# A change to a kernel

A Trainium2 kernel in Tile. Each change is traced through the code before it is run; then its result is given, and at the end why.

## The inputs

From the reference program:

~~~python
D_MODEL = 1024
BATCH = 1
SEQ = 256
DEPTH = 2
GRID_W = 64
CTX_LEN = 256
N_MIXERS = 2
N_A = (DEPTH + 1) // 2
N_B = DEPTH // 2
D_MIX = D_MODEL
CHUNK = 128
CM_GROUPS = 8
CM_GROUP_DIM = D_MIX // CM_GROUPS
SSM_GROUP = 16
SSM_GROUPS = D_MIX // SSM_GROUP
SSM_STATE = 64
PEER_HEADS = 8
PEER_KEYS = 128
PEER_EXPERTS = PEER_KEYS * PEER_KEYS
PEER_TOPK = 16
PEER_DKEY = 512
PEER_DHALF = PEER_DKEY // 2
PEER_BLOCK = 128
N_MOD = 6
EPS = 1e-6
kernel_name = "hybrid_gmlp_s5_peer_dit"
~~~

The reference program's inputs, by name, type and shape:

~~~text
x: float32 [1, 256, 1024]
c: float32 [1, 1024]
ctx: float32 [1, 256, 1024]
c_ctx: float32 [1024]
ada_w: float32 [2, 1024, 6144]
ada_b: float32 [2, 6144]
norm1_g: float32 [2, 1024]
norm2_g: float32 [2, 1024]
final_g: float32 [1024]
cm_w_in: float32 [1, 1024, 2048]
cm_ln_g: float32 [1, 1024]
cm_ln_b: float32 [1, 1024]
cm_w_s: float32 [1, 8, 128, 128]
cm_b_s: float32 [1, 8, 128]
cm_w_out: float32 [1, 1024, 1024]
ssm_w_in: float32 [1, 1024, 1024]
ssm_lam_re: float32 [1, 2, 64, 64]
ssm_lam_im: float32 [1, 2, 64, 64]
ssm_log_step: float32 [1, 2, 64]
ssm_b_re: float32 [1, 2, 64, 64, 16]
ssm_b_im: float32 [1, 2, 64, 64, 16]
ssm_c_re: float32 [1, 2, 64, 16, 64]
ssm_c_im: float32 [1, 2, 64, 16, 64]
ssm_d: float32 [1, 1024]
ssm_w_out: float32 [1, 1024, 2048]
peer_w_q: float32 [2, 1024, 4096]
peer_keys: float32 [2, 8, 2, 128, 256]
peer_u: float32 [2, 16384, 1024]
peer_v: float32 [2, 16384, 1024]
~~~

## The kernel

This version passes the check below. Parts that the changes do not touch are left out, as marked.

~~~python
import math
from contextlib import ExitStack
import concourse.bass as bass
import concourse.tile as tile
from concourse import mybir
from concourse._compat import with_exitstack
from concourse.masks import make_identity
F32 = mybir.dt.float32
F32R = mybir.dt.float32r
F16 = mybir.dt.float16
I32 = mybir.dt.int32
U32 = mybir.dt.uint32
# ... lines 13 to 15 left out
P = 128
D = 1024
KB = D // P
SEQ = 256
CTX = 256
T = SEQ + CTX
HEADS = 8
KEYS = 128
# ... lines 24 to 26 left out
GROUPS = 64
GC = 16
NST = 64
L = 8
NDENSE = 384
AHEAD0 = 64
WB = 2
# ... lines 34 to 39 left out
AHEAD1 = 48
M = SEQ // L
@with_exitstack
def tile_hybrid(ctx: ExitStack, tc: tile.TileContext, I, out, stop=None):
    nc = tc.nc
    cp = ctx.enter_context(tc.tile_pool(name="cp", bufs=1))
    ps = ctx.enter_context(tc.tile_pool(name="ps", bufs=1, space=bass.MemoryType.PSUM))
    dr = ctx.enter_context(tc.tile_pool(name="dr", bufs=1, space=bass.MemoryType.DRAM))
    banks = [list(range(8)), 0]
    def bank():
        b = banks[0][banks[1] % len(banks[0])]
        banks[1] += 1
        return ps.tile([P, 512], F32, name=f"bk{b}")
    def use_banks(*b):
        banks[0] = list(b)
    def load(dst, src):
        nc.sync.dma_start(dst, src)
    def pool(name, bufs=1, side=None):
        return tc.tile_pool(name=name, bufs=bufs, side=side, reuse_waits="tile")
    cT = cp.tile([P, KB, 2], F32, name="cT")
    load(cT, I["cc"].rearrange("(b p) t -> p b t", p=P))
    nc.scalar.activation(cT, cT, AF.Silu)
    ident = cp.tile([P, P], F32, name="ident")
    make_identity(nc, ident[:])
    ones = cp.tile([P, P], F32, name="ones")
    nc.vector.memset(ones, 1.0)
    XT = cp.tile([P, KB, T], F32, name="XT")
    ng = cp.tile([P, 5, KB], F32, name="ng")
    ab = cp.tile([P, 2, 48], F32, name="ab")
    load(ab, I["ada_b"])
    load(ng, I["norm_g"])
    def start(pl):
        load(XT[:, :, 0:SEQ], I["x"].rearrange("(b p) t -> p b t", p=P))
        for b in range(0, KB, 2):
            pos = pl.tile([P, 2, SEQ], F32, name="pos", bufs=2)
            load(pos, I["pos"][b * P:(b + 2) * P, :].rearrange("(b p) t -> p b t", p=P))
# ... lines 76 to 81 stand in the diff
        for a, n, s in ((A1, i, 8), (A2, 2 + i, 32)):
            if s <= f < s + 8:
                b = slice(f - s, f - s + nf)
                nc.vector.tensor_scalar(a[:, i, b], mod[:, i, f:f + nf, :], 1.0, None, op0=OP.add)
                nc.vector.tensor_tensor(a[:, i, b], a[:, i, b],
                                        ng[:, n, b].unsqueeze(2).to_broadcast([P, nf, 2]), op=OP.mult)
    def ada_pe(pa, f):
        pm = bank()
        for q in range(2):
            w = pa.tile([P, 4, 512], F32, name="adaw")
            load(w, I["ada_w0"][q * 512:(q + 1) * 512, f * 512:(f + 1) * 512].rearrange("(b p) f -> p b f", p=P))
            for b in range(4):
                nc.tensor.matmul(pm[0:2, :], cT[:, 4 * q + b, :], w[:, b, :], start=(q + b == 0), stop=(q + b == 4))
        row = pa.tile([2, 512], F32, name="adar")
        nc.scalar.copy(row, pm[0:2, :])
        pm = bank()
        for j in range(4):
            nc.tensor.transpose(pm[:, 2 * j:2 * j + 2], row[:, j * P:(j + 1) * P], ident[0:2, 0:2])
# ... lines 100 to 103 left out
    def ada_dve(pa, blocks):
        cB = pa.tile([P, 2, D], F32, name="cB", bufs=1)
        for t in range(2):
            load(cB[:, t], I["cr"][t:t + 1].to_broadcast([P, D]))
        nc.scalar.activation(cB, cB, AF.Silu)
        for i, f in blocks:
            w = pa.tile([P, D], F32, name="adat")
            r0 = f * P - (0 if i else 3 * D)
            load(w, I[f"ada_t{i}"][r0:r0 + P, :])
            for t in range(2):
                scr = pa.tile([P, D], F32, name="adas", bufs=1)
                nc.vector.scalar_tensor_tensor(scr, w, 1.0, cB[:, t], op0=OP.mult, op1=OP.mult,
                                               accum_out=mod[:, i, f, t:t + 1])
            if f % 8 == 7:
                m = mod[:, i, f - 7:f + 1, :]
                nc.vector.tensor_tensor(m, m, ab[:, i, f - 7:f + 1].unsqueeze(2).to_broadcast([P, 8, 2]), op=OP.add)
                scale_cols(i, f - 7, 8)
            yield
    def drain(g):
        for _ in g:
            pass
    SH1, G1, SH2, G2 = 0, 16, 24, 40
    PARTS = ((0, 0, SEQ), (1, SEQ, T))
# ... lines 127 to 134 left out
    def norm_add(pl, pm, b, t0, t1):
        sq = pl.tile([P, t1 - t0], F32, name="sq", bufs=2)
        nc.scalar.activation(sq, XT[:, b, t0:t1], AF.Square)
        nc.tensor.matmul(pm, ones, sq, start=(b == 0), stop=(b == KB - 1))
    def norm_end(pl, pm, n, r=None):
        v, y = (pl.tile([P, n], F32, name=f"{k}r") for k in "vy")
        if r is None:
            r = pl.tile([P, n], F32, name="rr")
        nc.vector.tensor_scalar(v, pm, 1.0 / D, EPS, op0=OP.mult, op1=OP.add)
        return rsqrt(v, r, y)
    def rstd(pl, t0, t1):
        pm = bank()[:, :t1 - t0]
        for b in range(KB):
            norm_add(pl, pm, b, t0, t1)
        return norm_end(pl, pm, t1 - t0)
    turn = [0]
    def split(hi, lo, src, dve=1, gps=1):
        turn[0] += 1
        nc.scalar.activation(hi, src, AF.Copy)
        e = nc.vector if turn[0] % (dve + gps) < dve else nc.gpsimd
        e.tensor_tensor(lo, src, hi.bitcast(F32), op=OP.subtract)
    def mm3(o, pairs):
        n = len(pairs)
        for i, ((ah, al), (bh, bl)) in enumerate(pairs):
            nc.tensor.matmul(o, ah, bh, start=(i == 0), stop=False)
            nc.tensor.matmul(o, ah, bl, start=False, stop=False)
            nc.tensor.matmul(o, al, bh, start=False, stop=(i == n - 1))
    def modulate(pl, r, i, a, sh, parts, keep=None):
        base, end = parts[0][1], parts[-1][2]
        for b in range(KB):
            u = pl.tile([P, end - base], F32, name="mu", bufs=2)
            for c, t0, t1, hh, hl in parts:
                x = u[:, t0 - base:t1 - base]
                bias = mod[:, i, sh + b, c:c + 1]
                nc.vector.scalar_tensor_tensor(x, XT[:, b, t0:t1], a[:, i, b, c:c + 1], r[:, t0 - base:t1 - base],
                                               op0=OP.mult, op1=OP.mult)
                nc.scalar.activation(hh[:, b], x, AF.Identity, bias=bias)
                nc.vector.scalar_tensor_tensor(hl[:, b], x, bias, hh[:, b].bitcast(F32), op0=OP.add, op1=OP.subtract)
                if keep is not None:
                    keep(b, c, t0, x, bias)
    def residual(src, i, b, gate, part, view=lambda x: x):
        c, c0, c1 = part
        nc.vector.scalar_tensor_tensor(view(XT[:, b, c0:c1]), src, mod[:, i, gate + b, c:c + 1],
                                       view(XT[:, b, c0:c1]), op0=OP.mult, op1=OP.add)
    def dump(ap):
        nc.sync.dma_start(out.rearrange("(b p) t -> p b t", p=P), ap)
    def gmlp(hh, hl, r, vpump, vdone, upump, mid, pump):
        n = T
        nj = n // P
        FC = 256
        nf = D // FC
        with ExitStack() as st:
            gw = st.enter_context(pool("gw", 2))
            pv = st.enter_context(pool("gm"))
            def weights(src, f, lo):
                w = gw.tile([P, KB, FC], F32, name="gww")
                load(w, src[:, f * FC:(f + 1) * FC].rearrange("(b p) f -> p b f", p=P))
                wh = gw.tile([P, KB, FC], F32R, name="gwh")
                wl = gw.tile([P, KB, FC], F32R, name="gwl")
# ... lines 194 to 204 left out
            def u_chunk(f):
                wh, wl = weights(I["cm_w_in"], f, (0, 1))
                for j in range(2):
                    pm = bank()
                    js = slice(j * P, (j + 1) * P)
# ... lines 210 to 235 left out
            for f in range(nf, 2 * nf):
                wh, wl = weights(I["cm_w_in"], f, (1, 2))
                for j in range(nj):
                    pm = bank()
                    js = slice(j * P, (j + 1) * P)
# ... lines 241 to 257 left out
            pg = st.enter_context(pool("gu"))
# ... lines 259 to 263 left out
            pn = ps.tile([P, 512], F32, name="bk7")
            for f in range(nf):
                wh, wl = weights(I["cm_w_out"], f, (1, 2))
                for j in range(2):
                    pm = bank()
                    js = slice(j * P, (j + 1) * P)
                    mm3(pm, [((wh[:, b, js], wl[:, b, js]), (uh[:, b], ul[:, b])) for b in range(KB)])
                    for part in PARTS:
                        residual(pm[:, part[1]:part[2]], 0, 2 * f + j, G1, part)
                    norm_add(pg, pn, 2 * f + j, 0, T)
                pump(3)
            norm_end(pg, pn, T, r)
    i128 = cp.tile([P, KEYS], F32, name="i128")
    nc.gpsimd.iota(i128, pattern=[[1, KEYS]], base=0, channel_multiplier=0,
                   allow_small_or_imprecise_dtypes=True)
    i16 = i128[:, 0:TOPK]
    iot = cp.tile([P, KEYS, 4], F16, name="iot")
    nc.vector.tensor_copy(iot, i128.unsqueeze(2).to_broadcast([P, KEYS, 4]))
# ... lines 282 to 287 left out
    def route(pr, S, gates, ids, kk, big={}):
# ... lines 289 to 292 left out
        for g in range(2):
            sv = pr.tile([P, HH, 2, TOPK], F32, name="sv")
            si = pr.tile([P, HH, 2, TOPK], U32, name="si")
            for h in range(HH):
                for k in range(2):
                    scr = pr.tile([P, KEYS], F32, name="scr")
# ... lines 299 to 319 left out
                nc.vector.tensor_tensor(oh, pf.unsqueeze(3).to_broadcast(full),
                                        i16[:, None, None, :].to_broadcast(full), op=OP.is_equal)
                nc.gpsimd.tensor_tensor(oh, oh, sf[:, :, half, :].unsqueeze(2).to_broadcast(full), op=OP.mult)
                nc.vector.tensor_reduce(kk[half][:, HH * g:HH * g + HH], oh, axis=AX.X, op=OP.add)
                yield 2.5
        if ids is not None:
            nc.vector.scalar_tensor_tensor(ids, kk[0], float(KEYS), kk[1], op0=OP.mult, op1=OP.add)
        te = pr.tile(m3, F32, name="te")
        nc.vector.tensor_tensor(te, tv, tv[:, :, 0:1].to_broadcast(m3), op=OP.subtract)
        nc.scalar.activation(te, te, AF.Exp)
        sm = pr.tile([P, HEADS], F32, name="sm")
        nc.vector.tensor_reduce(sm, te, axis=AX.X, op=OP.add)
# ... lines 332 to 348 stand in the diff
                wl = pw.tile([P, D], F32R, name="wql")
                split(wh, wl, w, *lo)
                for e in range(2):
# ... lines 352 to 361 stand in the diff
                    nc.tensor.transpose(pm[:, d * P:(d + 1) * P], wt[:, (4 * e + d) * P:(4 * e + d + 1) * P], ident)
                nc.scalar.copy(W[:, 4 * e:4 * e + 4, :], pm.rearrange("p (d m) -> p d m", d=4))
            nc.scalar.dma_start(wp_d[i][hk // 4][:, :, hk % 4 * KEYS:(hk % 4 + 1) * KEYS], W)
            yield
    def scores(i, pieces, S, done=lambda q: None, lo=(1, 2)):
        with pool(f"sc{i}", 2, side="right") as pw:
            for q in range(8):
                w = pw.tile([P, KB, 256], F32, name="wpi")
                load(w, wp_d[i][q // 2][:, :, (q % 2) * 256:(q % 2 + 1) * 256])
                wh = pw.tile([P, KB, 256], F32R, name="wph")
                wl = pw.tile([P, KB, 256], F32R, name="wpl")
                for b in range(0, KB, 2):
                    split(wh[:, b:b + 2], wl[:, b:b + 2], w[:, b:b + 2], *lo)
                for (hh, hl), s in zip(pieces, S):
                    pm = bank()
                    mm3(pm[:, :256], [((hh[:, b], hl[:, b]), (wh[:, b], wl[:, b])) for b in range(KB)])
                    nc.scalar.copy(s[:, q].rearrange("p k m -> p (k m)"), pm[:, :256])
                done(q)
    def add_back(i, acc, a0, m, p0=0):
        c = int(a0 >= SEQ)
        for q in range(2):
            pm = bank()
            for b in range(4):
                nc.tensor.transpose(pm[:, b * P:b * P + m], acc[p0:p0 + m, (4 * q + b) * P:(4 * q + b + 1) * P],
                                    ident[p0:p0 + m, p0:p0 + m])
            for b in range(4):
                residual(pm[:, b * P:b * P + m], i, 4 * q + b, G2, (c, a0, a0 + m))
    def gather_units(pg, i, hn, gates, ids, nh, finish, step=2):
        acc = pg.tile([P, D], F32, name="acc")
        dots = pg.tile([P, HEADS, TOPK], F32, name="dots")
        wts = pg.tile([P, HEADS, TOPK], F32, name="wts")
        def rows(table, h, k):
            r = pg.tile([P, D], F32, name="row", bufs=ROWS)
            tc.keep_in_program_order(nc.gpsimd.indirect_dma_start(
                out=r[:], out_offset=None, in_=I[f"peer_{table}{i}"],
                in_offset=bass.IndirectOffsetOnAxis(ap=ids[:, h, k:k + 1], axis=0)))
            return r
        for h in range(nh + 1):
            if h < nh:
                for k in range(TOPK):
                    r = rows("u", h, k)
                    scr = pg.tile([P, D], F16, name="gscr")
# ... lines 404 to 407 left out
                nc.scalar.activation(wts[:, h], dots[:, h], AF.Gelu_apprx_tanh)
# ... lines 409 to 424 left out
    def gate_units(pg, i, gates, kk, nt, g0, second):
        R = 4
        tr = pg.tile([P, 3, P], F32, name="jT", bufs=1)
        pm = bank()
# ... lines 429 to 434 left out
        gs = pg.tile([P, P], F32, name="gs", bufs=1)
# ... lines 436 to 471 left out
    def dense(pd, back_pool, i, n, hh, hl, ahead, keep, abanks, vbanks, during, between, pump,
              dve=(0, 1), vdve=(1, 1)):
        nb = (n + P - 1) // P
# ... lines 475 to 498 left out
        def back(k1):
# ... lines 500 to 515 left out
            wh = pb.tile([P, n], F32R, name="wh", bufs=WB + 1)
            wl = pb.tile([P, n], F32R, name="wl", bufs=WB + 1)
            split(wh, wl, w, 1, 0)
            first, last = k1 == 0, k1 == KEYS - 1
            for q in range(2):
# ... lines 521 to 523 left out
                for t in range(nb):
                    js = slice(t * P, min(n, (t + 1) * P))
# ... lines 526 to 553 left out
    def cmul(pool, orr, oi, ar, ai, br, bi, shape):
        t1 = pool.tile([P] + shape, F32, name=f"cm1_{shape[0]}")
        t2 = pool.tile([P] + shape, F32, name=f"cm2_{shape[0]}")
        nc.vector.tensor_tensor(t1, ar, br, op=OP.mult)
        nc.vector.tensor_tensor(t2, ai, bi, op=OP.mult)
        t3 = pool.tile([P] + shape, F32, name=f"cm3_{shape[0]}")
        t4 = pool.tile([P] + shape, F32, name=f"cm4_{shape[0]}")
        nc.vector.tensor_tensor(t3, ar, bi, op=OP.mult)
        nc.vector.tensor_tensor(t4, ai, br, op=OP.mult)
        nc.vector.tensor_sub(orr, t1, t2)
        nc.vector.tensor_add(oi, t3, t4)
    G = GROUPS
    bt_d = dr.tile([P, 2, G, P], F32, name="bt_d")
# ... lines 567 to 570 left out
    def s5_setup(pp, sm):
# ... lines 572 to 612 left out
        t1 = sm.tile([P, G], F32, name="dt1")
# ... lines 614 to 639 left out
    def s5_units(pw, cf, PB, PC, bdgs):
        sh = [P, 4, L, GC]
        def powers(o, src, pw_, sign):
            xr, xi = (src[:, r].unsqueeze(2).to_broadcast(sh) for r in range(2))
            yr, yi = (pw_[:, r].rearrange("p s g -> p g s").unsqueeze(3).to_broadcast(sh) for r in range(2))
            t = pw.tile(sh, F32, name="tp", bufs=4)
# ... lines 646 to 648 left out
            t = pw.tile(sh, F32, name="tp", bufs=4)
# ... lines 650 to 655 left out
        for q in range(16):
            gs = slice(q * 4, (q + 1) * 4)
            if q % 4 == 0:
                g16 = slice(q * 4, q * 4 + 16)
                b4 = pw.tile([P, 2, 16, GC], F32, name="b4")
                load(b4, I["s5_b"][:, :, g16].rearrange("r p g c -> p r g c"))
                c4 = pw.tile([P, 2, 16, GC], F32, name="c4")
                load(c4, I["s5_c"][:, :, g16].rearrange("r p g c -> p r g c"))
                bb = pw.tile([P, 2, 16, GC], F32, name="bb")
                fr, fi = (cf[:, r, g16].unsqueeze(2).to_broadcast([P, 16, GC]) for r in range(2))
                t = pw.tile([P, 16, GC], F32, name="tb")
# ... lines 667 to 669 left out
                t = pw.tile([P, 16, GC], F32, name="tb")
# ... lines 671 to 673 left out
            gl = slice((q % 4) * 4, (q % 4) * 4 + 4)
            Bd = pw.tile([P, 2] + sh[1:], F32, name="Bd", bufs=3)
            powers((Bd[:, 0], Bd[:, 1]), bb[:, :, gl], PB[:, :, :, gs], 1)
            BTq = pw.tile([P, 2, 4, P], F32, name="BTq", bufs=3)
            for r in range(2):
                pm = bank()
                for g in range(4):
                    nc.tensor.transpose(pm[:, g * P:(g + 1) * P], Bd[:, r, g].rearrange("p s c -> p (s c)"), ident)
                nc.scalar.copy(BTq[:, r], pm.rearrange("p (g n) -> p g n", g=4))
            nc.scalar.dma_start(bt_d[:, :, gs], BTq)
            yield
            bdg = bdgs[q % 3]
            for k, rows in enumerate((slice(0, 64), slice(64, 128), slice(0, 128))):
                nc.scalar.copy(bdg[rows, :, :, k * GC:(k + 1) * GC], bb[rows, :, gl])
            Cd = pw.tile([P, 2, 4, L + 1, GC], F32, name="Cd", bufs=3)
            nc.scalar.copy(Cd[:, 0, :, L, :], c4[:, 0, gl])
            nc.scalar.activation(Cd[:, 1, :, L, :], c4[:, 1, gl], AF.Copy, scale=-1.0)
            powers((Cd[:, 0, :, 0:L], Cd[:, 1, :, 0:L]), c4[:, :, gl], PC[:, :, :, gs], -1)
            nc.sync.dma_start(cd_d[:, :, gs], Cd[:, :, :, 0:L, :])
            wk = pw.tile([48, 4, 144], F32, name="wk", bufs=3)
            for g2 in range(2):
                pm = bank()
                for g in range(2):
                    for r in range(2):
                        nc.tensor.matmul(pm[:48, g * 144:(g + 1) * 144], bdg[:, r, 2 * g2 + g, :],
                                         Cd[:, r, 2 * g2 + g].rearrange("p s c -> p (s c)"), start=(r == 0), stop=(r == 1))
                nc.scalar.copy(wk[:, 2 * g2:2 * g2 + 2].rearrange("p g n -> p (g n)"), pm[:48, :288])
            nc.scalar.dma_start(w_d[:, gs, 0:7, :], wk[16:32, :, 16:128].rearrange("p g (j c) -> p g j c", c=GC))
# ... lines 702 to 751 stand in the diff
                cur = 0
                while n > 1:
                    n //= 2
                    k = cur % 2
                    ar, ai = pwr[:, 2 * k], pwr[:, 2 * k + 1]
                    ev = E[:, M:M + 2 * n].rearrange("p (m two) r g -> p two m r g", two=2)
# ... lines 758 to 767 stand in the diff
                    nc.gpsimd.tensor_tensor(t2, ev[:, 0, :, 1], bar, op=OP.mult)
                    nc.vector.tensor_sub(zr, zr, t1)
                    nc.vector.tensor_add(zi, zi, t2)
                    nc.vector.tensor_tensor(zr, zr, ev[:, 1, :, 0], op=OP.add)
                    nc.vector.tensor_tensor(zi, zi, ev[:, 1, :, 1], op=OP.add)
# ... lines 773 to 781 stand in the diff
                    nc.scalar.copy(HH[0:64, i], h[0:64])
# ... lines 783 to 795 stand in the diff
            with pool("s5r", 2) as pr:
                for b in range(KB):
                    gs = slice(b * 8, (b + 1) * 8)
                    Tm = pr.tile([P, 8, P], F32, name="Tm")
                    for s in range(L):
                        load(Tm[s * GC:(s + 1) * GC].rearrange("p g (j c) -> p g j c", c=GC),
                             w_d[:, gs, 7 - s:15 - s, :])
                    Cr = pr.tile([P, 2, 8, P], F32, name="Cr")
                    load(Cr, cd_d[:, :, gs].rearrange("p r g s c -> p r g (s c)"))
                    O = pr.tile([M, L, 8, GC], F32, name="O5")
                    for q in range(2):
                        pm = bank()
                        for g in range(4):
                            gl = 4 * q + g
                            gg = b * 8 + gl
                            o = pm[:M, g * P:(g + 1) * P]
                            nc.tensor.matmul(o, U8[:, gg, 0:M], Tm[:, gl, :], start=True, stop=False)
                            for r in range(2):
                                nc.tensor.matmul(o, HH[:, :, r, gg], Cr[:, r, gl, :], start=False, stop=(r == 1))
                        nc.scalar.copy(O[:, :, 4 * q:4 * q + 4, :].rearrange("p s g c -> p g s c"),
# ... lines 816 to 847 stand in the diff
        return gates, kk
    def run(*gens):
        gens = list(gens)
        while gens:
            for g in list(gens):
                try:
                    cost = next(g)
                except StopIteration:
                    gens.remove(g)
                    continue
                yield cost
    def chain(*gens):
        for g in gens:
            yield from g
    def spread(*items):
        state = [[g, n, a, b, 0] for g, n, a, b in items]
        def pump(t):
            for s in state:
                g, n, a, b, _ = s
                while s[4] < n * min((t - a) / (b - a), 1.0):
                    s[4] += next(g, None) or 1
        return pump
    def layer0():
        n = NDENSE
        low = ExitStack()
        p1 = low.enter_context(pool("h1", side="right"))
        hh1 = p1.tile([P, KB, T], F32R, name="hh1")
        hl1 = p1.tile([P, KB, T], F32R, name="hl1")
        tail = ExitStack()
        s5p = tail.enter_context(pool("s5p", side="right"))
        with pool("ada0", 3) as pa, pool("n1") as pn:
            ada_pe(pa, 0)
            with pool("s5s", side="right") as sm:
                tabs = s5_setup(s5p, sm)
            tables = s5_units(tail.enter_context(pool("s5w", 2, side="right")), *tabs)
            def go(k):
                for _ in range(k):
                    next(tables, None)
            ada_pe(pa, 1)
            start(pn)
            go(2)
            ada_pe(pa, 2)
            go(2)
            r = rstd(pn, 0, T)
            ada_pe(pa, 3)
            modulate(pn, r, 0, A1, SH1, [(c, t0, t1, hh1[:, :, t0:t1], hl1[:, :, t0:t1]) for c, t0, t1 in PARTS])
            ada_pe(pa, 4)
            ada_pe(pa, 5)
            go(12)
        late = ExitStack()
        units = []
        ada = []
        def vdone():
            drain(tables)
            tail.close()
            units.append(wprime_units(tail.enter_context(pool("wp0", 2, side="right")), 0, (1, 0)))
        def mid():
            drain(units[0])
            tail.close()
# ... lines 907 to 913 stand in the diff
        use_banks(*range(8))
        late.close()
        if stop == "gmlp":
            return
        with pool("hx") as ph, pool("hold", side="right") as pk, ExitStack() as hold:
            hh = ph.tile([P, KB, n], F32R, name="hxh")
            hl = ph.tile([P, KB, n], F32R, name="hxl")
            gk = [routes(ph, j) for j in range(4)]
            hn = pk.tile([P, D], F32, name="hn")
            ids = pk.tile([P, HEADS, TOPK], I32, name="ids")
            pg = hold.enter_context(pool("gth", side="right"))
            scr = ExitStack()
            pS = scr.enter_context(pool("S", side="right"))
            S = [pS.tile([P, HEADS, 2, KEYS], F32, name=f"S{j}") for j in range(3)]
            pr = scr.enter_context(pool("rt0", side="right"))
            s3 = ExitStack()
            S.append(s3.enter_context(pool("S3", side="right")).tile([P, HEADS, 2, KEYS], F32, name="S3"))
            with pool("hc") as pc:
                ch = pc.tile([P, KB, P], F32R, name="hch")
                cl = pc.tile([P, KB, P], F32R, name="hcl")
                with pool("n2", side="right") as pn:
                    pmn = [None]
                    def keep(b, c, t0, x, bias):
                        if t0 != n:
                            return
                        u = pn.tile([P, P], F32, name="ku", bufs=2)
                        nc.scalar.activation(u, x, AF.Identity, bias=bias)
                        if b % 4 == 0:
                            pmn[0] = bank()
                        nc.tensor.transpose(pmn[0][:, (b % 4) * P:(b % 4 + 1) * P], u, ident)
                        if b % 4 == 3:
                            nc.scalar.copy(hn[:, (b - 3) * P:(b + 1) * P], pmn[0])
                    modulate(pn, r2, 0, A2, SH2,
                             [(0, 0, SEQ, hh[:, :, 0:SEQ], hl[:, :, 0:SEQ]),
                              (1, SEQ, n, hh[:, :, SEQ:n], hl[:, :, SEQ:n]), (1, n, T, ch, cl)], keep)
                cut = [(hh[:, :, j * P:(j + 1) * P], hl[:, :, j * P:(j + 1) * P]) for j in range(3)] + [(ch, cl)]
                rt = [route(pr, S[j], gk[j][0], ids if j == 3 else None, gk[j][1]) for j in range(4)]
                scores(0, cut, S, lambda q: [next(rt[3]) for _ in range(3)] if q in (4, 6) else None)
            drain(rt[3])
            s3.close()
            gathers = gather_units(pg, 0, hn, gk[3][0], ids, HEADS, lambda acc: add_back(0, acc, n, P))
            pt = scr.enter_context(pool("gt0", 2, side="right"))
            ga = [gate_units(pt, 0, gk[j][0], gk[j][1], P, j * P // GT, nc.vector if j == 2 else nc.gpsimd) for j in range(3)]
            work = chain(rt[0], run(rt[1], ga[0]), run(rt[2], ga[1]), ga[2])
            with pool("de0", 2) as pd, ExitStack() as rs:
                early = EARLY0
                first = spread((work, 250, 0, 1), (gathers, early, 0, 1))
                rest = []
                def during(k):
                    first((k + 1) / (AHEAD0 - 6))
                def between():
                    drain(work)
                    scr.close()
                    pa = rs.enter_context(pool("ada1", 2, side="right"))
                    ada = ada_dve(pa, [(0, f) for f in range(40, 48)] + [(1, f) for f in range(16)])
                    cut = (AHEAD0 - KEEP0) / (2 * KEYS - AHEAD0)
                    rest.append(spread((gathers, MID0, 0.0, cut), (gathers, 128 - early - MID0, cut, 0.97), (ada, 24, cut, 0.9)))
                    use_banks(1)
                    rs.callback(lambda: [drain(gathers), drain(ada)])
                use_banks(2, 3, 4, 5, 6, 7)
                dense(pd, lambda: rs.enter_context(pool("db0", 2, side="right")), 0, n, hh, hl, AHEAD0, KEEP0, (0, 1), (2, 3, 4, 5, 6, 7),
# ... lines 975 to 997 stand in the diff
            cut = [(hh[:, :, j * P:(j + 1) * P], hl[:, :, j * P:(j + 1) * P]) for j in range(2)]
            pr = scr.enter_context(pool("rt1", 1, side="right"))
            rt = [route(pr, S[j], gk[j][0], None, gk[j][1]) for j in range(2)]
            scores(1, cut, S, lambda q: [next(rt[0]) for _ in range(3)] if q in (4, 6) else None)
# ... lines 1002 to 1016 stand in the diff
        return dump(XT)
    layer1()
    if stop == "s5":
        return dump(XT)
    with pool("fin") as pf:
        r = rstd(pf, 0, SEQ)
        y = pf.tile([P, KB, SEQ], F32, name="yout")
        for b in range(KB):
            nc.vector.scalar_tensor_tensor(y[:, b], XT[:, b, 0:SEQ], ng[:, 4, b:b + 1], r, op0=OP.mult, op1=OP.mult)
        nc.sync.dma_start(out.rearrange("(b p) t -> p b t", p=P), y)
def _pos_embed():
    import numpy as np
    half = D // 2
# ... lines 1030 to 1033 left out
    r = np.repeat(np.arange(SEQ // 64, dtype=np.float32), 64)
    c = np.tile(np.arange(64, dtype=np.float32), SEQ // 64)
    return np.concatenate([one(r), one(c)], axis=-1).astype(np.float32)
def _layout(v):
# ... lines 1038 to 1040 left out
    cols = lambda a: a.reshape(-1, P).T
    a = {
        "x": c(v["x"][0].T), "ctx": c(v["ctx"][0].T), "pos": c(_pos_embed().T),
        "cc": c(np.stack([v["c"][0], v["c_ctx"]], axis=1)),
        "cr": c(np.stack([v["c"][0], v["c_ctx"]])),
        "ada_w0": c(v["ada_w"][0][:, :3 * D]), "ada_t0": c(v["ada_w"][0][:, 3 * D:].T), "ada_t1": c(v["ada_w"][1].T),
# ... lines 1047 to 1051 left out
        "ssm_w_in": c(v["ssm_w_in"][0]), "ssm_w_out": c(v["ssm_w_out"][0]), "ssm_d": c(cols(v["ssm_d"][0])),
        "lam": c(np.stack([v["ssm_lam_re"][0], v["ssm_lam_im"][0]]).transpose(0, 1, 3, 2).reshape(2, P, GROUPS)),
        "log_step": c(v["ssm_log_step"][0]),
        "s5_b": c(np.stack([v["ssm_b_re"][0], v["ssm_b_im"][0]]).transpose(0, 1, 3, 2, 4).reshape(2, P, GROUPS, GC)),
        "s5_c": c(np.stack([v["ssm_c_re"][0], v["ssm_c_im"][0]]).transpose(0, 1, 4, 2, 3).reshape(2, P, GROUPS, GC)),
# ... lines 1057 to 1060 left out
    for i in range(2):
        a[f"peer_ut{i}"] = c(v["peer_u"][i].reshape(KEYS, KEYS, KB, P).transpose(0, 3, 2, 1))
        a[f"peer_v{i}"] = c(v["peer_v"][i])
    return a
def kernel(**inputs):
# ... lines 1066 to 1072 left out
    I = {n: nc.dram_tensor(n, a.shape, _mybir.dt.from_np(a.dtype), kind="ExternalInput").ap()
         for n, a in arrays.items()}
    out = nc.dram_tensor("out", (D, SEQ), F32, kind="ExternalOutput").ap()
# ... lines 1076 to 1079 left out
~~~

## The check

Each version is built for the chip and then run in the instruction-level simulator with its race detector on. The run must end, and the outputs must be finite and agree with the reference within bounds. A version can fail by a data race, a semaphore race, a deadlock, NaN or inf, wrong values, a read of memory that it has not written, or a refusal by the build. The simulator fills memory that was never written with NaN and refuses most reads of bytes that still belong to an earlier tile. Tile gives a tile its slot at its first write; tiles of one tag take their slots in the order in which the code first writes them, while other ready work may be reordered; a deadlock over slots is found when the kernel is built.

## Change 1, to the kernel above

~~~diff
--- before.py
+++ after.py
@@ -76,6 +76,7 @@
             nc.vector.tensor_add(XT[:, b:b + 2, 0:SEQ], XT[:, b:b + 2, 0:SEQ], pos)
         load(XT[:, :, SEQ:T], I["ctx"].rearrange("(b p) t -> p b t", p=P))
     mod = cp.tile([P, 2, 48, 2], F32, name="mod")
+    r2 = cp.tile([P, T], F32, name="r2")
     A1 = cp.tile([P, 2, KB, 2], F32, name="A1")
     A2 = cp.tile([P, 2, KB, 2], F32, name="A2")
     def scale_cols(i, f, nf):
@@ -332,17 +333,17 @@
         nc.vector.reciprocal(sm, sm)
         nc.vector.tensor_tensor(gates, te, sm.unsqueeze(2).to_broadcast(m3), op=OP.mult)
     wp_d = [[dr.tile([P, KB, 512], F32, name=f"wp{i}_{q}") for q in range(4)] for i in range(2)]
-    def wprime_units(pw, i, lo=(1, 1)):
+    def wprime_units(pw, i, lo=(1, 1), nb=2):
         for hk in range(2 * HEADS):
             h, k = hk // 2, hk % 2
-            kT = pw.tile([P, 2, KEYS], F32, name="kT")
+            kT = pw.tile([P, 2, KEYS], F32, name="kT", bufs=nb)
             load(kT, I["peer_keys"][i, h, k].rearrange("(b p) m -> p b m", p=P))
-            kh = pw.tile([P, 2, KEYS], F32R, name="kh")
-            kl = pw.tile([P, 2, KEYS], F32R, name="kl")
+            kh = pw.tile([P, 2, KEYS], F32R, name="kh", bufs=nb)
+            kl = pw.tile([P, 2, KEYS], F32R, name="kl", bufs=nb)
             split(kh, kl, kT, 1, 0)
             pms = [bank() for _ in range(2)]
             for b in range(2):
-                w = pw.tile([P, D], F32, name="wqT", bufs=3)
+                w = pw.tile([P, D], F32, name="wqT", bufs=nb + 1)
                 r0 = h * 512 + k * 256 + b * P
                 load(w, I["peer_w_q"][i, r0:r0 + P, :])
                 wh = pw.tile([P, D], F32R, name="wqh")
@@ -352,10 +353,10 @@
                     es = slice(e * 512, (e + 1) * 512)
                     for n, (x, y) in enumerate(((kh, wh), (kh, wl), (kl, wh))):
                         nc.tensor.matmul(pms[e], x[:, b], y[:, es], start=(b + n == 0), stop=(b + n == 3))
-            wt = pw.tile([P, D], F32, name="wt")
+            wt = pw.tile([P, D], F32, name="wt", bufs=nb)
             nc.scalar.copy(wt[:, 0:512], pms[0])
             nc.vector.tensor_copy(wt[:, 512:1024], pms[1])
-            W = pw.tile([P, KB, KEYS], F32, name="wpo")
+            W = pw.tile([P, KB, KEYS], F32, name="wpo", bufs=nb)
             for e in range(2):
                 pm = bank()
                 for d in range(4):
@@ -702,50 +703,57 @@
             nc.scalar.dma_start(w_d[:, gs, 7, :], wk[32:48, :, 128:144])
             nc.scalar.dma_start(w_d[:, gs, 8:15, :], wk[0:16, :, 0:112].rearrange("p g (j c) -> p g j c", c=GC))
             yield
-    def s5():
+    def s5(r2, mid, late):
         NC_ = M + CTX // L
-        u_d = dr.tile([D, L, NC_], F32, name="u_d")
-        with pool("s5m") as pm_, pool("s5x", 2) as px:
-            uT = pm_.tile([P, KB, L, NC_], F32, name="uT5")
+        uy_d = dr.tile([KB, 8, GC, L, NC_], F32, name="u_d")
+        right = ExitStack()
+        pe = right.enter_context(pool("s5e", side="right"))
+        E = pe.tile([P, NC_, 2, G], F32, name="E5")
+        with pool("s5m") as pm_:
+            uX = pm_.tile([P, KB, L, M], F32, name="uX")
+            U8 = pm_.tile([P, G, NC_], F32, name="U8")
+            def injections(b, px):
+                gs = slice(b * 8, (b + 1) * 8)
+                for r in range(2):
+                    BT = px.tile([P, 8, P], F32, name="BT")
+                    load(BT, bt_d[:, r, gs])
+                    pm = bank()
+                    for g in range(8):
+                        nc.tensor.matmul(pm[:, g * 64:(g + 1) * 64], BT[:, g, :], U8[:, b * 8 + g, :],
+                                         start=True, stop=True)
+                    pv = pm.rearrange("p (g m) -> p m g", g=8)
+                    nc.scalar.copy(E[0:64, :, r, gs], pv[0:64])
+                    nc.vector.tensor_copy(E[64:128, 0:M, r, gs], pv[64:128, M - 1::-1])
+                    nc.vector.tensor_copy(E[64:128, M:NC_, r, gs], pv[64:128, NC_ - 1:M - 1:-1])
             with pool("s5h") as ph:
                 hh = ph.tile([P, KB, T], F32R, name="hT5h")
                 hl = ph.tile([P, KB, T], F32R, name="hT5l")
-                r = rstd(ph, 0, T)
-                modulate(ph, r, 1, A1, SH1, [(c, t0, t1, hh[:, :, t0:t1], hl[:, :, t0:t1]) for c, t0, t1 in PARTS])
-                for f in range(4):
-                    w = px.tile([P, KB, 256], F32, name="s5w")
-                    load(w, I["ssm_w_in"][:, f * 256:(f + 1) * 256].rearrange("(b p) f -> p b f", p=P))
-                    wh = px.tile([P, KB, 256], F32R, name="s5wh")
-                    wl = px.tile([P, KB, 256], F32R, name="s5wl")
-                    for q in range(2):
-                        split(wh[:, 4 * q:4 * q + 4], wl[:, 4 * q:4 * q + 4], w[:, 4 * q:4 * q + 4])
-                    for j in range(2):
+                with pool("s5n") as pn:
+                    r = rstd(pn, 0, T)
+                    modulate(pn, r, 1, A1, SH1, [(c, t0, t1, hh[:, :, t0:t1], hl[:, :, t0:t1]) for c, t0, t1 in PARTS])
+                with pool("s5x", 2) as px:
+                    for b in range(KB):
+                        w = px.tile([P, KB, P], F32, name="s5w")
+                        load(w, I["ssm_w_in"][:, b * P:(b + 1) * P].rearrange("(b p) f -> p b f", p=P))
+                        wh = px.tile([P, KB, P], F32R, name="s5wh")
+                        wl = px.tile([P, KB, P], F32R, name="s5wl")
+                        for q in range(2):
+                            split(wh[:, 4 * q:4 * q + 4], wl[:, 4 * q:4 * q + 4], w[:, 4 * q:4 * q + 4])
                         pm = bank()
-                        js = slice(j * P, (j + 1) * P)
-                        mm3(pm, [((wh[:, b, js], wl[:, b, js]), (hh[:, b], hl[:, b])) for b in range(KB)])
-                        nc.scalar.copy(uT[:, 2 * f + j].rearrange("p s m -> p m s"),
-                                       pm.rearrange("p (m s) -> p m s", s=L))
-            nc.sync.dma_start(u_d.rearrange("(b p) s m -> p b s m", p=P), uT)
+                        mm3(pm, [((wh[:, k], wl[:, k]), (hh[:, k], hl[:, k])) for k in range(KB)])
+                        uT = px.tile([P, L, NC_], F32, name="uT5")
+                        nc.scalar.copy(uT.rearrange("p s m -> p m s"), pm.rearrange("p (m s) -> p m s", s=L))
+                        nc.scalar.dma_start(uy_d[b].rearrange("g c s m -> (g c) s m"), uT)
+                        nc.vector.tensor_copy(uX[:, b], uT[:, :, 0:M])
+                        for s in range(L):
+                            load(U8[s * GC:(s + 1) * GC, b * 8:(b + 1) * 8, :], uy_d[b, :, :, s, :].rearrange("g c m -> c g m"))
+                        if b >= 2:
+                            injections(b - 2, px)
+                    for b in (KB - 2, KB - 1):
+                        injections(b, px)
             HH = pm_.tile([P, M, 2, G], F32, name="HH")
-            U8 = pm_.tile([P, G, NC_], F32, name="U8")
-            for s in range(L):
-                load(U8[s * GC:(s + 1) * GC], u_d[:, s, :].rearrange("(g c) m -> c g m", c=GC))
-            with pool("s5e") as pe:
-                E = pe.tile([P, NC_, 2, G], F32, name="E5")
-                for r in range(2):
-                    for q in range(8):
-                        BT = px.tile([P, 8, P], F32, name="BT")
-                        load(BT, bt_d[:, r, q * 8:(q + 1) * 8])
-                        pm = bank()
-                        for g in range(8):
-                            nc.tensor.matmul(pm[:, g * 64:(g + 1) * 64], BT[:, g, :], U8[:, q * 8 + g, :],
-                                             start=True, stop=True)
-                        pv = pm.rearrange("p (g m) -> p m g", g=8)
-                        gs = slice(q * 8, (q + 1) * 8)
-                        nc.scalar.copy(E[0:64, :, r, gs], pv[0:64])
-                        nc.vector.tensor_copy(E[64:128, 0:M, r, gs], pv[64:128, M - 1::-1])
-                        nc.vector.tensor_copy(E[64:128, M:NC_, r, gs], pv[64:128, NC_ - 1:M - 1:-1])
-                pwr = pe.tile([P, 6, G], F32, name="pwr")
+            with pool("s5t") as pt:
+                pwr = pt.tile([P, 6, G], F32, name="pwr")
                 nc.vector.tensor_copy(pwr[:, 0], a8r)
                 nc.vector.tensor_copy(pwr[:, 1], a8s[:, 1])
                 n = CTX // L
@@ -758,10 +766,10 @@
                     sh = [P, n, G]
                     bar = ar[:, None, :].to_broadcast(sh)
                     bai = ai[:, None, :].to_broadcast(sh)
-                    zr = pe.tile([P, n, G], F32, name="zr", tag="zr")
-                    zi = pe.tile([P, n, G], F32, name="zi", tag="zi")
-                    t1 = pe.tile([P, n, G], F32, name="zt", tag="zt")
-                    t2 = pe.tile([P, n, G], F32, name="zu", tag="zu")
+                    zr = pt.tile([P, n, G], F32, name="zr", tag="zr")
+                    zi = pt.tile([P, n, G], F32, name="zi", tag="zi")
+                    t1 = pt.tile([P, n, G], F32, name="zt", tag="zt")
+                    t2 = pt.tile([P, n, G], F32, name="zu", tag="zu")
                     nc.vector.tensor_tensor(zr, ev[:, 0, :, 0], bar, op=OP.mult)
                     nc.gpsimd.tensor_tensor(t1, ev[:, 0, :, 1], bai, op=OP.mult)
                     nc.vector.tensor_tensor(zi, ev[:, 0, :, 0], bai, op=OP.mult)
@@ -773,9 +781,9 @@
                     nc.vector.tensor_copy(E[:, M:M + n, 0], zr)
                     nc.vector.tensor_copy(E[:, M:M + n, 1], zi)
                     if n > 1:
-                        cmul(pe, pwr[:, 2 - 2 * k], pwr[:, 3 - 2 * k], ar, ai, ar, ai, [G])
+                        cmul(pt, pwr[:, 2 - 2 * k], pwr[:, 3 - 2 * k], ar, ai, ar, ai, [G])
                     cur += 1
-                h = px.tile([P, 2, G], F32, name="hst")
+                h = pt.tile([P, 2, G], F32, name="hst", bufs=3)
                 nc.vector.tensor_copy(h, E[:, M])
                 a8b = a8r[:, None, :].to_broadcast([P, 2, G])
                 for i in range(M):
@@ -783,13 +791,16 @@
                     nc.scalar.copy(HH[64:128, M - 1 - i], h[64:128])
                     if i == M - 1:
                         break
-                    t1 = px.tile([P, 2, G], F32, name="ht1")
-                    t2 = px.tile([P, 2, G], F32, name="ht2")
+                    t1 = pt.tile([P, 2, G], F32, name="ht1", bufs=2)
+                    t2 = pt.tile([P, 2, G], F32, name="ht2", bufs=2)
                     nc.vector.tensor_tensor(t2, h[:, ::-1, :], a8s, op=OP.mult)
                     nc.vector.tensor_tensor(t1, h, a8b, op=OP.mult)
                     nc.vector.tensor_add(t1, t1, E[:, i])
-                    h = px.tile([P, 2, G], F32, name="hst")
+                    h = pt.tile([P, 2, G], F32, name="hst", bufs=3)
                     nc.vector.tensor_add(h, t1, t2)
+            right.close()
+            mid()
+            po = right.enter_context(pool("s5o", 2, side="right"))
             yT = pm_.tile([P, KB, L, M], F32, name="yT")
             dsk = pm_.tile([P, KB], F32, name="dsk")
             load(dsk, I["ssm_d"])
@@ -816,32 +827,37 @@
                                        pm[:M, :].rearrange("p (g s c) -> p g s c", g=4, s=L))
                     pm = bank()
                     for s in range(L):
-                        nc.tensor.matmul(pm[:, s * M:(s + 1) * M], O[:, s].rearrange("p g c -> p (g c)"), ident[:M, :M], start=True, stop=True)
-                    nc.vector.scalar_tensor_tensor(yT[:, b], uT[:, b, :, 0:M], dsk[:, b:b + 1],
+                        nc.tensor.transpose(pm[:, s * M:(s + 1) * M], O[:, s].rearrange("p g c -> p (g c)"), ident[:M, :M])
+                    nc.vector.scalar_tensor_tensor(yT[:, b], uX[:, b], dsk[:, b:b + 1],
                                                    pm[:, 0:SEQ].rearrange("p (s m) -> p s m", s=L),
                                                    op0=OP.mult, op1=OP.add)
-            nc.scalar.activation(yT, yT, AF.Gelu_apprx_tanh)
+                    late()
+            yh = po.tile([P, KB, SEQ], F32R, name="yh", bufs=1)
+            yl = po.tile([P, KB, SEQ], F32R, name="yl", bufs=1)
             yf = yT.rearrange("p b s m -> p b (s m)")
-            with pool("s5o", 2) as po:
-                yh = po.tile([P, KB, SEQ], F32R, name="yh", bufs=1)
-                yl = po.tile([P, KB, SEQ], F32R, name="yl", bufs=1)
-                for q in range(2):
-                    split(yh[:, 4 * q:4 * q + 4], yl[:, 4 * q:4 * q + 4], yf[:, 4 * q:4 * q + 4], 1, 0)
-                for fb in range(KB):
-                    pv = bank()
-                    pg = bank()
-                    for o, c0 in ((pv, 0), (pg, D)):
-                        w = po.tile([P, KB, P], F32, name="wo")
-                        load(w, I["ssm_w_out"][:, c0 + fb * P:c0 + (fb + 1) * P].rearrange("(b p) f -> p b f", p=P))
-                        wh = po.tile([P, KB, P], F32R, name="woh")
-                        wl = po.tile([P, KB, P], F32R, name="wol")
-                        split(wh, wl, w)
-                        mm3(o[:, :SEQ], [((wh[:, b], wl[:, b]), (yh[:, b], yl[:, b])) for b in range(KB)])
-                    sg = po.tile([P, SEQ], F32, name="sg")
-                    nc.scalar.activation(sg, pg[:, :SEQ], AF.Sigmoid)
-                    nc.vector.tensor_mul(sg, sg, pv[:, :SEQ])
-                    residual(sg.rearrange("p (s m) -> p s m", s=L), 1, fb, G1, PARTS[0],
-                             lambda x: x.rearrange("p (m s) -> p s m", s=L))
+            for b in range(KB):
+                nc.scalar.activation(yf[:, b], yf[:, b], AF.Gelu_apprx_tanh)
+                split(yh[:, b], yl[:, b], yf[:, b], 1, 0)
+            pn = ps.tile([P, 512], F32, name="bk7")
+            for fb in range(KB):
+                pv = bank()
+                pg = bank()
+                for o, c0 in ((pv, 0), (pg, D)):
+                    w = po.tile([P, KB, P], F32, name="wo")
+                    load(w, I["ssm_w_out"][:, c0 + fb * P:c0 + (fb + 1) * P].rearrange("(b p) f -> p b f", p=P))
+                    wh = po.tile([P, KB, P], F32R, name="woh")
+                    wl = po.tile([P, KB, P], F32R, name="wol")
+                    split(wh, wl, w, 1, 2)
+                    mm3(o[:, :SEQ], [((wh[:, b], wl[:, b]), (yh[:, b], yl[:, b])) for b in range(KB)])
+                sg = po.tile([P, SEQ], F32, name="sg")
+                nc.scalar.activation(sg, pg[:, :SEQ], AF.Sigmoid)
+                nc.vector.tensor_mul(sg, sg, pv[:, :SEQ])
+                residual(sg.rearrange("p (s m) -> p s m", s=L), 1, fb, G1, PARTS[0],
+                         lambda x: x.rearrange("p (m s) -> p s m", s=L))
+                norm_add(po, pn[:, 0:SEQ], fb, 0, SEQ)
+                late()
+            norm_end(po, pn[:, 0:SEQ], SEQ, r2[:, 0:SEQ])
+        right.close()
     def routes(pl, c):
         gates = pl.tile([P, HEADS, TOPK], F32, name=f"gates{c}")
         kk = [pl.tile([P, HEADS, TOPK], F32, name=f"k{h}{c}") for h in range(2)]
@@ -907,7 +923,6 @@
             low.close()
             ada.append(ada_dve(late.enter_context(pool("adb0", 2, side="right")), [(0, f) for f in range(24, 40)]))
         use_banks(*range(7))
-        r2 = cp.tile([P, T], F32, name="r2")
         gmlp(hh1, hl1, r2, lambda: go(4), vdone, lambda: [next(units[0], None) for _ in range(4)], mid,
              lambda k: [next(ada[0], None) for _ in range(k)])
         drain(ada[0])
@@ -975,23 +990,27 @@
                       during, between, lambda t: rest[0](t))
             use_banks(*range(8))
     def layer1():
-        with pool("wp1", 2) as wp, pool("adb1", 2, side="right") as pa:
-            ada = ada_dve(pa, [(1, f) for f in range(16, 48)])
-            for _ in wprime_units(wp, 1):
-                next(ada)
-                next(ada)
-            drain(ada)
-        s5()
+        n = SEQ
+        ws = ExitStack()
+        units = wprime_units(ws.enter_context(pool("wp1", 2, side="right")), 1, nb=1)
+        late = ExitStack()
+        ada = []
+        def mid():
+            drain(units)
+            ws.close()
+            ada.append(ada_dve(late.enter_context(pool("adb1", 2, side="right")), [(1, f) for f in range(16, 40)]))
+        use_banks(*range(7))
+        s5(r2, mid, lambda: [next(ada[0], None) for _ in range(2)])
+        late.close()
+        use_banks(*range(8))
         if stop == "s5":
             return
-        n = SEQ
         with pool("hx1") as ph:
             hh = ph.tile([P, KB, n], F32R, name="hxh")
             hl = ph.tile([P, KB, n], F32R, name="hxl")
             gk = [routes(ph, j) for j in range(2)]
             with pool("n3") as pn:
-                r = rstd(pn, 0, n)
-                modulate(pn, r, 1, A2, SH2, [(0, 0, n, hh, hl)])
+                modulate(pn, r2, 1, A2, SH2, [(0, 0, n, hh, hl)])
             scr = ExitStack()
             pS = scr.enter_context(pool("S1", side="right"))
             S = [pS.tile([P, HEADS, 2, KEYS], F32, name=f"S{j}") for j in range(2)]
@@ -1002,15 +1021,18 @@
             pt = scr.enter_context(pool("gt1", 2, side="right"))
             ga = [gate_units(pt, 1, gk[j][0], gk[j][1], P, j * P // GT, nc.vector if j == 1 else nc.gpsimd) for j in range(2)]
             work = chain(rt[0], run(rt[1], ga[0]), ga[1])
-            with pool("de1", 2) as pd:
+            with pool("de1", 2) as pd, ExitStack() as rs:
+                rest = []
                 units = spread((work, 160, 0, 1))
                 def during(k):
                     units((k + 1) / (AHEAD1 - 6))
                 def between():
                     drain(work)
                     scr.close()
+                    pa = rs.enter_context(pool("adb2", 2, side="right"))
+                    rest.append(spread((ada_dve(pa, [(1, f) for f in range(40, 48)]), 8, 0.1, 0.8)))
                 use_banks(2, 3, 4, 5, 6, 7)
-                dense(pd, lambda: pd, 1, n, hh, hl, AHEAD1, 8, (0, 1), (4, 5, 6, 7), during, between, lambda t: None)
+                dense(pd, lambda: pd, 1, n, hh, hl, AHEAD1, 8, (0, 1), (4, 5, 6, 7), during, between, lambda t: rest[0](t))
                 use_banks(*range(8))
     layer0()
     if stop in ("gmlp", "peer0"):
~~~

### Trace

1. Hunks in order.
- `r2` [P,512] F32 moves from `layer0` to the outer body, still in `cp`.
- `wprime_units` gets `nb`: bufs of kT, kh, kl, wt, wpo become `nb`, wqT `nb + 1`.
- `s5(r2, mid, late)`: DRAM tile `uy_d` [8,8,16,8,64]; E in right pool s5e; `uX` and U8 in s5m; weights in 128-column blocks; `injections` two blocks behind; norm tiles in s5n.
- Scan temporaries move to s5t; hst bufs 3.
- E is closed, `mid()` runs, s5o opens on the right.
- Skip term reads `uX`; identity matmul becomes `nc.tensor.transpose`; `late()` per block.
- Output loop adds a norm sum in bk7 and writes `r2[:, 0:SEQ]`.
- `layer1`: wp1 right with nb=1, adb1 in `mid`, banks 0 to 6 during s5, `modulate` uses `r2`.
- Layer 1 dense: adb2 pool, ada blocks 40 to 47 pumped by `rest`.

2. Is every name bound? `r2` is created before `layer0` and `layer1` are defined and neither assigns it now. `s5` takes it as a parameter. `n = SEQ` moves to the top of `layer1`. `rest` is filled in `between` before `rest[0](t)` is legal; layer 0 passes the same kind of lambda to the same `dense`. The pump lines of `dense` are left out.

3. Projection, b=0. `mm3(pm, ...)` gives [128,512]: wh[:, k] is [128,128], hh[:, k] is [128,512]. With token t = m*8+s, `pm.rearrange("p (m s) -> p m s", s=L)` is [128,64,8], equal to the permuted uT [128,8,64]. The store views `uy_d[b]` as [(8·16),8,64], matching. Load for s: source c g m = [16,8,64]; destination U8[16s:16s+16, 8b:8b+8, :] is [16,8,64]. Channel order b*128+g*16+c agrees with the old `(g c)`. Blocks 4 and 7 differ only by base.

4. Can the load on the sync queue overtake the store from the scalar queue? Two DMAs are not ordered by queue, as the Trainium skill's DMA page says; a completion wait is needed. `uy_d` is a tile of pool `dr`, so the read of written bytes is a tracked dependency, with a generated wait. uT5 has two slots; its third first write waits for the store and the `uX` copy of the first.

5. Injections. At b=2, `injections(0)` reads U8 groups 0..7, whose 128 partitions were filled by eight loads at b=0. At b=7 it handles 5; the tail handles 6 and 7, so all eight run. Each fills, for each r, 8·64 = 512 columns of one bank; each region has its own start and no accumulation follows. E[0:64] gets all m; E[64:128] gets 0:M reversed and M:64 reversed. With r=0,1 every element of E is written before `ev` reads it. BT has two slots, released by matmuls that depend only on earlier work. No slot cycle.

6. Scan. `hst` with three slots: h(i+1) is written from t1, t2, which read h(i); two live values suffice. zr, zi, zt, zu keep their tags with bufs 1 and the same lifetimes. `h` for i=31 is copied to HH before the break; HH rows 0..31 are complete on both halves.

7. Stack order on the right: wp1, s5e; `right.close()` removes s5e on top; `mid` drains and closes wp1, opens adb1; s5o opens above it; the final `right.close()` removes s5o, then `late.close()` removes adb1. LIFO holds. Left: s5h contains s5n, then s5x; then s5t, then s5r. An ExitStack can be entered again after close.

8. wprime with nb=1: kT for hk=1 waits for the split of hk=0; kh waits for its matmuls; wqT's two slots serve b=0,1; wt's copy waits for the transposes, W's copies for the DMA store. All releases come from earlier unit work. Banks: two pms, then one for each e; four of seven consecutive banks, so no pending pms is displaced. bk7 has no user then.

9. Space, since the right side grew. wp1: 3·1024 + 3·8192 + 2·4096 = 35840. E: 64·128·4 = 32768. s5m over its life: uX 8192, U8 16384, HH 16384, yT 8192, dsk 32 = 49184. s5h 32768. s5x: 3·8192 + 4096 + 8192 = 36864. Sum 187424. Printed cp: XT 16384, ident and ones 1024, cT 64, ng 160, ab 384, mod 768, r2 2048, A1 and A2 256, i128 512, iot 1024 = 22624. Total 210048 against about 212,800, about 2,800 left. a8r and a8s look like 768 more, leaving about 2,000. Left-out `cp` allocations could eat this, if any; the printed bytes fit. The s5n phase is smaller (14336 instead of 36864). The later phase with adb1 20480 and s5o about 49 KiB, without s5h, s5x and E, is far lower.

10. Transpose: input O[:, s] is [32,128], identity [32,32], output [128,32] F32, all fp32. Eight fill 256 columns, read as [p, s, m] by the skip term with uX[:, b] [128,8,32]. Its form matches `ada_pe`'s transpose with a [2,2] identity. No group accumulates in that bank.

11. Modulation values. Layer 0's `between` makes (1, 0..15), so SH1 and A1 exist. `late()` in the b loop runs 8·2 = 16 units: f = 16..31; the G1 bias is added at f=23, before the first residual. The fb loop does f=32..39 by fb=3; scale_cols(1,32,8) writes A2 at f=39. Is SH2 (24..31) ready? Yes, before the fb loop. Later `next(..., None)` calls are harmless.

12. G2 for layer 1 is f=40..47. The spread asks for 8 units by t=0.8; a None yield counts as 1, and the eighth call executes f=47 with its bias. It needs a pump with t at least 0.8 before the residual in `dense`; those lines are left out. Layer 0 gets its own G2 from `rest` under the same calls, and its divisor `2 * KEYS - AHEAD0` points to t being a fraction of the whole loop. adb2 takes 20480 on the right after `scr.close()` freed S1's 16384 plus rt1 and gt1 (wider in sum).

13. Norm in bk7. The Trainium skill's PSUM page says a start clears the bits of its own bank only. `bank()` gives 0..6 in s5, so the open group in bk7 is undisturbed by mm3. fb=0 starts, fb=7 stops; each squares XT after its residual, a tracked dependency. Each `sq` is [128,256]. `norm_end` writes r2[:, 0:256]; `modulate` with base 0, end 256 reads exactly that, and XT is unchanged between. ScalarE and VectorE read bk7 or other banks under Tile's ordering.

14. Output split: `yf[:, b]` is [128,256], gelu in place, then yh, yl of the same shape; lo is always on Vector. `split(wh, wl, w, 1, 2)` uses SBUF operands only, legal on GpSimd.

15. Weighing: no printed line gives a certain fault. The riskiest new access is the U8 load from `uy_d`, closed by `uy_d = dr.tile(...)` being tracked; the residual risks are the narrow space sum and G2's pump timing. The forecast is a pass.

Verdict before the run: it passes the check (chance of passing: 82 in 100).

### Result

The version passed the check.

## Why change 1 passed

A near version read memory that it had not written, or went out of bounds:

~~~text
RuntimeError: Attempt to read data for sbuf tensor mod_78 (id: 12) accessed memory that's uninitialized
~~~

From that version to this one:

~~~diff
--- before.py
+++ after.py
@@ -1022,5 +1022,6 @@
             ga = [gate_units(pt, 1, gk[j][0], gk[j][1], P, j * P // GT, nc.vector if j == 1 else nc.gpsimd) for j in range(2)]
             work = chain(rt[0], run(rt[1], ga[0]), ga[1])
-            with pool("de1", 2) as pd:
+            with pool("de1", 2) as pd, ExitStack() as rs:
+                rest = []
                 units = spread((work, 160, 0, 1))
                 def during(k):
@@ -1029,6 +1030,8 @@
                     drain(work)
                     scr.close()
+                    pa = rs.enter_context(pool("adb2", 2, side="right"))
+                    rest.append(spread((ada_dve(pa, [(1, f) for f in range(40, 48)]), 8, 0.1, 0.8)))
                 use_banks(2, 3, 4, 5, 6, 7)
-                dense(pd, lambda: pd, 1, n, hh, hl, AHEAD1, 8, (0, 1), (4, 5, 6, 7), during, between, lambda t: None)
+                dense(pd, lambda: pd, 1, n, hh, hl, AHEAD1, 8, (0, 1), (4, 5, 6, 7), during, between, lambda t: rest[0](t))
                 use_banks(*range(8))
     layer0()
~~~

Before the change, layer 1 ran `ada_dve(pa, [(1, f) for f in range(16, 48)])` and drained it. Now `mid` makes only `range(16, 40)`. Blocks 40 to 47 are G2 (`SH1, G1, SH2, G2 = 0, 16, 24, 40`), the gate of the final layer 1 residual, so `mod[:, 1, 40:48]` needs another writer.

The writer is `rest.append(spread((ada_dve(pa, [(1, f) for f in range(40, 48)]), 8, 0.1, 0.8)))` in `between`, pumped by `lambda t: rest[0](t)`. Each `next` computes one block. The eighth call starts once 8·(t - 0.1)/0.7 exceeds 7, so above t = 0.7125. It computes f=47 and, since `f % 8 == 7`, adds the bias to all eight blocks before yielding.

The near version lacked this generator and passed `lambda t: None`. Its message names `mod_78` as uninitialized. The two versions differ only in those lines, so the unwritten bytes are the G2 columns of layer 1. The reader is likely the residual inside `dense`, whose lines are left out. The rule, that a read of unwritten SBUF like this one is refused, comes from the check and the message. The pass shows that the pump calls reach f=47 before that read.

The trace in hindsight. The forecast was right. Step 12 decided it: G2 of layer 1 is blocks 40 to 47, filled only by the adb2 generator. Its words "It needs a pump with t at least 0.8" are false: the eighth call starts as soon as 7 < 8·(t - 0.1)/0.7, that is t above 0.7125.

Steps 4, 5 and 11 hold; step 11's count of 24 late units, ending at f=39, agrees with `range(16, 40)`. Step 9's 210048 bytes recounts correctly. Its "about 49 KiB" for s5o is slightly off: the printed tiles sum to 49152 bytes, which is 48 KiB, and nothing rests on the difference.

Step 12 rested on left-out lines of `dense` and a guess about what t means; step 9 on unprinted `cp` allocations and guessed sizes for `a8r` and `a8s`. The result settles both for the build and the simulator: the space fits and G2 is written in time. No run on a chip is shown.

To carry over. When a precompute that was drained in one place is cut into ranges spread over later phases, check that the ranges still cover every column read later. Then check that the pump reaches the last unit of each group of eight blocks, where the bias is added, before that group's first reader.
